# A change to a kernel

A Trainium2 kernel in raw Bass. Each change is traced through the code before it is run; then its result is given, and at the end why.

## The inputs

From the reference program:

~~~python
D_MODEL = 1024
BATCH = 1
SEQ = 256
DEPTH = 2
GRID_W = 64
D_MIX = D_MODEL
GROUP_W = D_MIX // 4
HEAD_DIM = 64
CONV_A_WIDTH = 31
GQA_HEADS = GROUP_W // HEAD_DIM
GQA_KV_HEADS = 2
CHUNK = 128
SGU_GROUPS = GROUP_W // HEAD_DIM
SGU_GROUP_DIM = GROUP_W // SGU_GROUPS
MLA_HEADS = GROUP_W // HEAD_DIM
MLA_Q_LORA = 3 * D_MODEL // 16
MLA_KV_LORA = D_MODEL // 8
MLA_NOPE = 64
MLA_ROPE = 32
MLA_V = GROUP_W // MLA_HEADS
Q_BLOCK = 128
ROPE_THETA = 10000.0
D_FF = 2816
FFN_CONV_WIDTH = 3
DEEPNORM_ALPHA = (2 * DEPTH) ** 0.25
DEEPNORM_BETA = (8 * DEPTH) ** -0.25
LN_EPS = 1e-5
RMS_EPS = 1e-6
SPLIT_SIZES = (2 * GROUP_W,
               GQA_HEADS * HEAD_DIM,
               GQA_KV_HEADS * HEAD_DIM,
               GQA_KV_HEADS * HEAD_DIM,
               2 * GROUP_W,
               MLA_Q_LORA,
               MLA_KV_LORA,
               MLA_ROPE)
D_IN_PROJ = sum(SPLIT_SIZES)
FFN_RESIDUAL = 0.5
SSD_HEADS = 16
SSD_HEAD_DIM = 64
SSD_GROUPS = 2
BLOCK = 128
def setup_inputs(seed=0):
    out = dict(first_inputs(seed))
    for name, value in second_inputs(seed + 1).items():
        if name != "x":
            out[name + "_2"] = value
    return out
def setup_inputs(seed=0):
    import zlib
    import numpy as np
    out = dict(_drawn_inputs(seed))
    spreads = {}
    factors = {'conv_a_b': 6.826,
     'ln_a_g': 8.0,
     'ln_a_b': 8.0,
     'qk_norm_q': 8.0,
     'qk_norm_k': 8.0,
     'sgu_ln_g': 8.0,
     'sgu_ln_b': 8.0,
     'sgu_b': 8.0,
     'mla_q_norm': 8.0,
     'mla_kv_norm': 8.0,
     'ffn_conv_b': 5.047,
     'mem_norm_2': 7.318,
     'mem_knorm_2': 8.0,
     'ssd_conv_b_2': 3.876,
     'attn_bqkv_2': 4.558,
     'attn_qnorm_2': 7.924,
     'attn_knorm_2': 8.0,
     'attn_sinks_2': 117.503,
     'attn_bo_2': 4.145,
     'xattn_norm_2': 8.0,
     'xattn_qnorm_2': 8.0}
    for name, (base, spread) in spreads.items():
        noise = np.random.default_rng([zlib.crc32(name.encode()), seed]).standard_normal(out[name].shape)
        drawn = base * np.exp(spread * noise) if base else spread * noise
        out[name] = __import__('jax').numpy.asarray(drawn.astype(out[name].dtype))
    for name, factor in factors.items():
        out[name] = (out[name] * factor).astype(out[name].dtype)
    return out
~~~

## The kernel

This version passes the check below. Parts that the changes do not touch are left out, as marked.

~~~python
from contextlib import ExitStack
import numpy as np
import concourse.bass as bass
from concourse import mybir
ALU = mybir.AluOpType
ACT = mybir.ActivationFunctionType
F32 = mybir.dt.float32
F32R = mybir.dt.float32r
AX_X = mybir.AxisListType.X
P = 128
T = 256
TT = T // P
D = 1024
KT = D // P
# ... lines 15 to 18 left out
UNIT = 2048
RING = 3
# ... lines 21 to 26 left out
MEM_HEADS = 4
# ... lines 28 to 43 left out
def constants():
    cols, total = constant_columns()
# ... lines 46 to 91 left out
    at, w = cols["mla_rot"]
# ... lines 93 to 103 left out
    pick = np.zeros((16, 16, P))
    for h in range(16):
        pick[h, h] = 1.0
# ... lines 107 to 119 stand in the diff
        groups.append([(f"ffn_conv_w{l}a", 88)])
        groups.append([(f"ffn_conv_w{l}b", 44), (f"ffn_conv_b{l}", 44)])
    where = {}
    for g, rows in enumerate(groups):
# ... lines 124 to 128 left out
    return len(groups), where
RAW_UNITS = {"mla0": "m0.mv", "mla1": "m1.mv", "pool": "spo3"}
# ... lines 131 to 135 left out
def weight_units():
    units = [(f"mem{j}", 1) for j in range(8)]
# ... lines 138 to 151 left out
    for n, (name, dmas) in enumerate(units):
        landed[n % RING] += 16 * dmas
        raw = name in RAW_UNITS
# ... lines 155 to 160 left out
    def next(self, sem, k=1):
        key = id(sem)
        self.value[key] = self.value.get(key, 0) + k
        if self.turn is None:
            return self.value[key]
        assert key in self.per, "a semaphore that the loop doesn't declare"
        return self.turn * self.per[key] + self.value[key]
# ... lines 168 to 179 left out
    def claim(self, bank, name):
        self.fills[bank] += 1
        assert name not in self.of, name
        self.of[name] = (bank, self.fills[bank])
        return self.fills[bank]
# ... lines 185 to 218 left out
def mixed_block_kernel(nc, inp, consts, mem_dram, out, upto=None):
    cols, ncols = constant_columns()
    ngroups, prow = parameter_rows()
    place = weight_units()
    names = Names()
    with ExitStack() as ctx:
        def sb(name, shape, dt=F32):
            return ctx.enter_context(nc.sbuf_tensor(name, shape, dt))
        def sem(name):
            return ctx.enter_context(nc.semaphore(name))
        bank = [ctx.enter_context(nc.psum_tensor(f"bank{b}", [P, HALF], F32)) for b in range(8)]
        raw = sb("raw", [P, RING, UNIT])
# ... lines 231 to 240 left out
        con = sb("con", [P, cols["pick"][0]])
        par = sb("par", [P, ngroups, P])
        wide = sb("wide", [P, 2, D])
        st = sb("st", [P, 64])
        eps = sb("eps", [P, 2])
        bn = sb("bn", [P, TT, 2, 6])
        mv = sb("mv", [P, TT, 2])
        sd = sb("sd", [P, TT])
# ... lines 249 to 256 left out
        work = sb("work", [P, WORK])
        top = {}
# ... lines 259 to 328 left out
        x_raw = carve("xat", KT, T)
        x_sq = carve("xat", KT, T)
        x_sd = carve("xat", 4, T, at=0)
        x_q = x_raw
        mem_k = carve("mem", KT, T, at=WORK - 4096)
        mem_v = carve("mem", TT, D, at=WORK - 2048)
        assert max(top["swa"], top["xat"]) <= WORK - 4096
        stage = carve("start", ngroups, P)
        memx = carve("start", TT, D)
        ident = con[:, cols["ident"][0]:cols["ident"][0] + P]
        def cst(name):
            a, w = cols[name]
            return con[:, a:a + w]
        def par_col(name, i=0):
            g, at, _ = prow[name]
            return par[:, g, at + i:at + i + 1]
# ... lines 345 to 349 left out
        mem_ready = sem("mem_ready")
        mem_out = sem("mem_out")
        mem_in = sem("mem_in")
# ... lines 353 to 359 stand in the diff
        x_in = sem("x_in")
        memx_in = sem("memx_in")
        wide_in = sem("wide_in")
# ... lines 363 to 365 left out
        z_ready = sem("z_ready")
        sd_ready = sem("sd_ready")
        var_ready = sem("var_ready")
# ... lines 369 to 376 left out
        norm_ready = sem("norm_ready")
# ... lines 378 to 397 left out
        vec_step = sem("vec_step")
# ... lines 399 to 401 left out
        RESIDUAL = {("mix_norm_2", l): (f"ffn1.{l}", 0.5) for l in range(2)}
        RESIDUAL |= {("xattn_norm_2", 0): ("ssd.out", 1.0), ("xattn_norm_2", 1): ("swa.out", 1.0)}
        RESIDUAL |= {("ffn2_norm_2", l): (f"xo{l}", 1.0) for l in range(2)}
# ... lines 405 to 414 stand in the diff
                    src = inp["ffn_conv_w"][int(name[-2])].rearrange("k (j p) -> (k j) p", p=P)
                    src = src[0:88] if name[-1] == "a" else src[88:132]
                elif name.startswith("ffn_conv_b"):
                    src = inp["ffn_conv_b"][int(name[-1])].rearrange("(j p) -> j p", p=P)
                elif name == "ssd_conv_w_2":
                    src = inp[key][0].rearrange("k (j p) -> (k j) p", p=P)
                elif name in ("qk_norm_q", "qk_norm_k", "attn_qnorm_2", "attn_knorm_2"):
                    for e in range(2):
                        loads.append((stage[at:at + n, g, 64 * e:64 * e + 64], inp[key]))
                    continue
                elif name == "mla_q_norm":
                    for l in range(2):
                        loads.append((stage[at + 2 * l:at + 2 * l + 1, g, :], inp[key][l:l + 1, 0:P]))
                        loads.append((stage[at + 2 * l + 1:at + 2 * l + 2, g, 0:64], inp[key][l:l + 1, P:192]))
                    continue
                elif name == "attn_bqkv_2":
                    src = inp[key][0, 0:1280].rearrange("(j p) -> j p", p=P)
                elif len(inp[key].shape) == 1:
                    src = inp[key].rearrange("(j p) -> j p", p=P)
                else:
# ... lines 435 to 441 stand in the diff
            SMALL_AT[phase] = at
        split_order = [name for name in place if place[name][3] is not None]
        def split_waits(q):
            n, slot, value, _ = place[split_order[q]]
# ... lines 446 to 471 left out
        def _(pe):
            seen = Count()
            mm = pe.matmul
            def claim(b, name):
                n = names.claim(b, name)
                if n >= 2:
                    pe.wait_ge(bank_drained[b], n - 1)
                return bank[b]
            def taken(name):
                b, n = names.of[name]
                pe.wait_ge(bank_drained[b], n)
# ... lines 483 to 487 left out
            def raw_weights(name):
                _, slot, value, _ = place[name]
# ... lines 490 to 519 left out
            def pair_fm(unit, b, name):
                w = weights(unit, (KT, 256))
                dst = claim(b, name)
                first = First()
# ... lines 524 to 526 left out
            def pair_tm(unit, b, name):
                w = weights(unit, (KT, 256))
                dst = claim(b, name)
                first = First()
# ... lines 531 to 533 left out
            def turn(src, tag):
                for b in range(4):
                    claim(b, f"{tag}.t{b}")
                for tt in range(TT):
                    pe.wait_ge(z_ready, seen.next(z_ready))
# ... lines 539 to 547 left out
            def out_rows(units, tag, bias=None):
# ... lines 549 to 556 left out
                for u, unit in enumerate(units):
                    pe.wait_ge(act_split, seen.next(act_split))
                    w = weights(unit, (2, D))
                    first = First()
                    end = u == len(units) - 1
                    for tt in range(TT):
                        for r in range(2):
                            for h in range(2):
                                b = 4 + 2 * tt + h
                                for p, (s, v) in enumerate(PASSES):
                                    ins = first(mm(bank[b][:, :], act[s][:, u % 2, r, P * tt:P * tt + P],
                                                   w[v][:, r, HALF * h:HALF * h + HALF],
                                                   start=u == 0 and r == 0 and p == 0 and bias is None,
                                                   stop=end and r == 1 and p == 2))
# ... lines 571 to 597 stand in the diff
                claim(b, f"{tag}.ms{h}")
                for c in range(2):
                    ins = mm(bank[b][:, 0:T], cst("mean256"), sq[:, 2 * h + c, :], start=c == 0, stop=c == 1)
                ins.then_inc(bank_full[b], 1)
# ... lines 602 to 604 left out
            def ffn_any(tag, prev):
                turned(prev)
                have = seen.next(act_split, 0)
                unit_names = [n for n, _ in ffn_units(tag)]
# ... lines 609 to 612 left out
                def up_pair(k, b, turns):
                    w = split_unit(k, turns, KT)
                    first = First()
# ... lines 616 to 626 left out
                def down(k, c, turns, last=False):
                    pe.wait_ge(act_split, have + c + 1 if turns is None else turns * 2 + have + c + 1)
                    w = split_unit(k, turns, 2)
                    first = First()
# ... lines 631 to 658 left out
            def attention(heads, tag, prob=prob):
# ... lines 660 to 668 left out
                def transposes(h, d):
# ... lines 670 to 672 left out
                    for s in range(TT):
                        for t in range(TT):
                            if P * s >= d["keys"][t]:
                                continue
                            dst = T * s + P * t - (P if s and d["keys"][0] < T else 0)
# ... lines 678 to 704 left out
            def mixer(l):
# ... lines 706 to 712 left out
                first = First()
# ... lines 714 to 722 left out
                first = First()
# ... lines 724 to 736 left out
                pe.wait_ge(norm_ready, seen.next(norm_ready))
# ... lines 738 to 748 left out
                first = First()
# ... lines 750 to 812 left out
            def ssd():
# ... lines 814 to 855 left out
                first = First()
                for k in range(4):
# ... lines 858 to 860 left out
                    src = mix[:, 8 + 2 * k:10 + 2 * k, :]
# ... lines 862 to 902 left out
            def swa():
# ... lines 904 to 907 left out
                first = First()
                pe.wait_ge(small_in, SMALL_AT["swa"])
                for tt in range(TT):
                    dst = bank[2][:, 256 * tt:256 * tt + 256]
# ... lines 912 to 922 left out
                pe.wait_ge(norm_ready, seen.next(norm_ready))
# ... lines 924 to 933 left out
                pe.wait_ge(norm_ready, seen.next(norm_ready, 4))
# ... lines 935 to 939 left out
            def xattn(l):
# ... lines 941 to 946 left out
                pe.wait_ge(norm_ready, seen.next(norm_ready, 4))
# ... lines 948 to 953 left out
        def _(act):
            seen = Count()
            def step(ins):
                ins.then_inc(act_step, 1)
                act.wait_ge(act_step, seen.next(act_step))
            def full(name):
                b, n = names.of[name]
                act.wait_ge(bank_full[b], n)
                return bank[b]
            def taken(name):
                b, n = names.of[name]
                act.wait_ge(bank_drained[b], n)
            def drained(name, ins):
                ins.then_inc(bank_drained[names.of[name][0]], 1)
            def copy(dst, src):
                return act.activation(dst, src, ACT.Copy)
            split_next = [0]
            def split():
                q = split_next[0]
                split_next[0] += 1
                slot, value, begun, n = split_waits(q)
                act.wait_ge(landed[slot], value)
                if begun is not None:
                    act.wait_ge(unit_passed, begun)
                copy(w_hi[:, q % RING, 0:n], raw[:, slot, 0:n]).then_inc(hi_ready, 1)
            def split_in_loop(tag, k, turn):
# ... lines 980 to 983 left out
                copy(w_hi[:, q % RING, :], raw[:, slot, :]).then_inc(hi_ready, 1)
            def take_stream(tag, gain, bias=None):
                for b in range(4):
                    full(f"{tag}.t{b}")
                    for j in range(2):
                        k = 2 * b + j
                        ins = act.activation((xt_hi if bias is None else xt_raw)[:, k, :],
                                             bank[b][:, T * j:T * j + T], ACT.Identity,
                                             scale=gain(k), bias=0.0 if bias is None else bias(k))
                    ins.then_inc(xhi_ready, 1)
            def out_rows(units):
# ... lines 995 to 1023 stand in the diff
                    if 1 <= j <= 4:
                        b = full(f"memk{j - 1}")
                        drained(f"memk{j - 1}", copy(mem_k[:, 2 * j - 2:2 * j, :], b[:, :]))
# ... lines 1027 to 1041 stand in the diff
            def deviation(tag, h):
                b = full(f"{tag}.ms{h}")
                drained(f"{tag}.ms{h}", act.activation(x_sd[:, h, :], b[:, 0:T], ACT.Sqrt, bias=eps[:, 1:2]))
            def norm(tag, l):
                if tag in ("mix", "ffn"):
                    for tt in range(TT):
                        act.wait_ge(var_ready, seen.next(var_ready))
                        act.activation(sd[:, tt:tt + 1], mv[:, tt, 1:2], ACT.Sqrt,
                                       bias=eps[:, 0:1]).then_inc(sd_ready, 1)
                    if (tag, l) == ("ffn", 1):
                        return
                    take_stream(f"{tag}{l}", lambda k: par_col(f"ln_{tag}_g", KT * l + k),
                                lambda k: par_col(f"ln_{tag}_b", KT * l + k))
# ... lines 1055 to 1057 left out
            def rms_of_stream(tag, l):
                for tt in range(TT):
                    if (tag, l) == ("ffn1_norm_2", 0):
                        act.wait_ge(var_ready, seen.next(var_ready))
# ... lines 1062 to 1065 left out
                    act.activation(sd[:, tt:tt + 1], st[:, tt:tt + 1], ACT.Sqrt, scale=1.0 / D,
                                   bias=eps[:, 1:2]).then_inc(sd_ready, 1)
# ... lines 1068 to 1116 left out
            def attention(heads, tag, prob=prob):
                def result(h):
                    d = heads[h]
                    if d["last"]:
                        g = sum(e["last"] for e in heads[:h])
                        b = full(f"{tag}.o{g}")
                        if len(d["v"]) == 2:
                            drained(f"{tag}.o{g}", copy(mix[:, d["tile"]:d["tile"] + 2, :], b[:, :]))
                        else:
                            drained(f"{tag}.o{g}", copy(mix[:, d["tile"], :], b[:, 0:T]))
                for h, d in enumerate(heads):
                    act.wait_ge(max_ready, seen.next(max_ready))
                    b = full(f"{tag}.s{h}")
                    for t in range(TT):
                        at, n = d["at"][t], d["keys"][t]
                        src = b if d["slope"] is None else prob[:, h % prob.shape[1], :]
# ... lines 1133 to 1137 left out
                    else:
                        act.activation(sinkexp[:, h % 2, :], nmax[:, h % 2, :], ACT.Exp,
                                       bias=w_sink[:, 0, h:h + 1]).then_inc(exp_ready, 1)
# ... lines 1141 to 1147 left out
            def turned_probs(h, heads, tag):
                b = full(f"{tag}.p{h}")
                n = sum(heads[h]["keys"])
                drained(f"{tag}.p{h}", copy(prob_t[:, h % 2, 0:n], b[:, 0:n]))
            def mixer(l):
# ... lines 1153 to 1160 left out
                drained(f"{t}.q", copy(g_raw[:, 0:2, :], b[:, :]))
# ... lines 1162 to 1164 left out
                drained(f"{t}.kv", copy(g_v[:, :, :], b[:, T:2 * T]))
# ... lines 1166 to 1177 left out
                drained(f"{t}.cq", copy(m_c[0:64, 1, :], b[0:64, T:2 * T]))
# ... lines 1179 to 1181 left out
                drained(f"{t}.ckv", copy(m_kr[64:96, :], b[64:96, T:2 * T]))
                b = full(f"{t}.qms")
                drained(f"{t}.qms", act.activation(g_sd[:, 0:2, :], b[:, :], ACT.Sqrt, bias=eps[:, 1:2]))
                b = full(f"{t}.kms")
                drained(f"{t}.kms", act.activation(g_sd[:, 2, :], b[:, 0:T], ACT.Sqrt, bias=eps[:, 1:2]))
# ... lines 1187 to 1193 left out
                drained(f"{t}.cms", act.activation(m_sd[:, 1, :], b[:, T:2 * T], ACT.Sqrt, scale=1.0 / 128,
                                                   bias=eps[:, 1:2]))
                act.wait_ge(var_ready, seen.next(var_ready))
                act.activation(sd[:, 0:TT], mv[:, :, 1], ACT.Sqrt, bias=eps[:, 0:1]).then_inc(sd_ready, 1)
# ... lines 1198 to 1212 left out
                for j in range(2):
                    ins = act.activation(mix[:, j, :], a_acc[:, j, :], ACT.Silu, scale=par_col("ln_a_g", 2 * l + j),
                                         bias=par_col("ln_a_b", 2 * l + j))
# ... lines 1216 to 1219 left out
            def ssd():
# ... lines 1221 to 1244 left out
                for k in range(4):
# ... lines 1246 to 1253 left out
                    drained(f"sp{k}", ins)
                for tt in range(TT):
                    for h in range(2):
                        b = full(f"sxt{tt}{h}")
                        drained(f"sxt{tt}{h}", copy(s_xtok[:, tt, HALF * h:HALF * h + HALF], b[:, :]))
                b = full("sbt")
                drained("sbt", copy(s_btok[:, :, :], b[:, 0:2 * P]))
# ... lines 1261 to 1269 left out
                for g in range(2):
                    b = full(f"sst{g}")
                    drained(f"sst{g}", copy(s_state[:, g, :], b[:, :]))
# ... lines 1273 to 1275 left out
                for tt in range(TT):
# ... lines 1277 to 1283 left out
                    act.activation(st[:, 16 + 2 * tt:18 + 2 * tt], st[:, 8 + 2 * tt:10 + 2 * tt], ACT.Sqrt,
                                   scale=1.0 / HALF, bias=eps[:, 1:2]).then_inc(sd_ready, 1)
# ... lines 1286 to 1296 left out
            def swa():
                def projected(j):
                    b = full(f"w{j}")
                    for e in range(2):
                        k = 2 * j + e
                        ins = act.activation(w_raw[:, k, :], b[:, T * e:T * e + T], ACT.Identity,
                                             bias=par_col("attn_bqkv_2", k))
# ... lines 1304 to 1307 left out
                def deviation_of(j):
                    b = full(f"wms{j}")
                    drained(f"wms{j}", act.activation(w_sq[:, 2 * j:2 * j + 2, :], b[:, :], ACT.Sqrt,
                                                      bias=eps[:, 1:2]))
# ... lines 1312 to 1316 left out
                drained("wv", copy(w_v[:, :, :], b[:, :]))
# ... lines 1318 to 1320 left out
                for kt in range(2):
                    b = full(f"wk{kt}")
                    drained(f"wk{kt}", copy(w_k[:, 2 * kt:2 * kt + 2, :], b[:, :]))
# ... lines 1324 to 1331 left out
            def xattn(l):
                split()
                for j in range(5):
                    if j < 3:
                        split()
                    if j < 4:
                        b = full(f"xq{l}.{j}")
                        drained(f"xq{l}.{j}", copy(x_raw[:, 2 * j:2 * j + 2, :], b[:, :]))
# ... lines 1340 to 1348 left out
        def _(dve):
            seen = Count()
            def step(ins):
                ins.then_inc(vec_step, 1)
                dve.wait_ge(vec_step, seen.next(vec_step))
            def full(name):
                b, n = names.of[name]
                dve.wait_ge(bank_full[b], n)
                return bank[b]
            def taken(name):
                b, n = names.of[name]
                dve.wait_ge(bank_drained[b], n)
            def drained(name, ins):
                ins.then_inc(bank_drained[names.of[name][0]], 1)
            def stt(out, in0, scalar, in1, op0, op1):
                return dve.scalar_tensor_tensor(out=out, in0=in0, scalar=scalar, in1=in1, op0=op0, op1=op1)
# ... lines 1365 to 1367 left out
                return ap.unsqueeze(1).broadcast_to([ap.shape[0], n, ap.shape[1]])
            def over(ap, n):
                return ap.unsqueeze(2).broadcast_to([ap.shape[0], ap.shape[1], n])
# ... lines 1371 to 1376 stand in the diff
                slot, _, _, n = split_waits(q)
                dve.wait_ge(hi_ready, q + 1)
                tt_(w_lo[:, q % RING, 0:n], raw[:, slot, 0:n], w_hi[:, q % RING, 0:n].bitcast(F32),
                    ALU.subtract).then_inc(unit_split, 1)
            def split_in_loop(tag, k, turn):
# ... lines 1382 to 1384 left out
                tt_(w_lo[:, q % RING, :], raw[:, slot, :], w_hi[:, q % RING, :].bitcast(F32),
                    ALU.subtract).then_inc(unit_split, 1)
            def split_operand(side, src):
                step(dve.tensor_copy(act_hi[:, side, :, :], src))
                tt_(act_lo[:, side, :, :], src, act_hi[:, side, :, :].bitcast(F32),
                    ALU.subtract).then_inc(act_split, 1)
            def out_rows(units, written):
                def pair(u):
                    written[u]()
                    if u >= 2:
                        dve.wait_ge(unit_passed, place[units[u - 2]][0] + 2)
# ... lines 1396 to 1405 stand in the diff
                    if biased:
                        part = slice(2 * b, 2 * b + 2)
                        step(dve.tensor_copy(xt_hi[:, part, :], xt_raw[:, part, :]))
                        ins = tt_(xt_lo[:, part, :], xt_raw[:, part, :], xt_hi[:, part, :].bitcast(F32), ALU.subtract)
                    else:
                        for j in range(2):
                            k = 2 * b + j
                            ins = stt(xt_lo[:, k, :], bank[b][:, T * j:T * j + T], gain(k),
                                      xt_hi[:, k, :].bitcast(F32), ALU.mult, ALU.subtract)
                    drained(f"{tag}.t{b}", ins)
            def stats(tt, src):
                for h in range(2):
                    ins = dve.bn_stats(bn[:, tt, h, :], src[:, HALF * h:HALF * h + HALF])
                step(ins)
                dve.bn_aggr(mv[:, tt, :], bn[:, tt, :, :]).then_inc(var_ready, 1)
            def center_scale(tt, dst, src):
# ... lines 1422 to 1437 stand in the diff
                dve.memset(eps[:, 1:2], RMS_EPS)
                dve.memset(a_pad[:, :, :], 0.0)
                dve.memset(zero[:, :], 0.0).then_inc(ready, 1)
                for tt in range(TT):
                    dve.wait_ge(sd_ready, seen.next(sd_ready))
# ... lines 1443 to 1462 stand in the diff
                    b = full(f"{name}.{tt}{h}")
                    part = x[:, tt, HALF * h:HALF * h + HALF]
                    if factor is None:
                        ins = stt(part, part, ALPHA, b[:, :], ALU.mult, ALU.add)
                    else:
                        ins = stt(part, b[:, :], factor, part, ALU.mult, ALU.add)
                    drained(f"{name}.{tt}{h}", ins)
            def norm(tag, l):
                if tag in ("mix", "ffn"):
                    dve.wait_ge(x_done, seen.next(x_done))
                    for tt in range(TT):
# ... lines 1474 to 1476 left out
                        stats(tt, x[:, tt, :])
                    if (tag, l) == ("ffn", 1):
                        dve.wait_ge(wide_in, 32 * 5)
                        for tt in range(TT):
                            step(center_scale(tt, z[:, tt, :], x[:, tt, :]))
                            step(tt_(z[:, tt, :], z[:, tt, :], wide[:, 0, :], ALU.mult))
                            tt_(x[:, tt, :], z[:, tt, :], wide[:, 1, :], ALU.add).then_inc(wide_used, 1)
                        dve.wait_ge(wide_used, 4 + TT)
# ... lines 1485 to 1490 stand in the diff
                    dve.memset(st[:, 32:33], 0.0).then_inc(var_ready, 1)
                    dve.memset(st[:, 33:34], 0.0).then_inc(var_ready, 1)
                else:
                    for tt in range(TT):
                        residual(tag, l, tt)
                for tt in range(TT):
                    dve.wait_ge(sd_ready, seen.next(sd_ready))
# ... lines 1498 to 1508 stand in the diff
                    b, n = names.of[f"{tag}.g{c}"]
                    dve.wait_ge(bank_drained[b], n if turn is None else turn + n)
                    b, n = names.of[f"{tag}.u{c}"]
# ... lines 1512 to 1527 left out
            def convffn(l):
# ... lines 1529 to 1531 left out
                def taps(c, name, dst, tile0, turn):
                    dve.wait_ge(center_ready, seen.next(center_ready))
                    b, n = names.of[name]
                    for g, side in ((wa, 0), (wb, 1)):
                        for j in range(2):
# ... lines 1537 to 1539 left out
                            src = bank[b][:, T * j:T * j + T - 1] if side == 0 else bank[b][:, T * j + 1:T * j + T]
# ... lines 1541 to 1605 left out
            def mixer(l):
# ... lines 1607 to 1615 left out
                for j in range(2):
                    dve.tensor_scalar(a_acc[:, j, :], a_pad[:, j, 0:T], par[:, g, j:j + 1],
                                      par_col("conv_a_b", 2 * l + j), ALU.mult, ALU.add).then_inc(vec_step, 1)
                done = seen.next(vec_step, 2)
                for tap0 in range(1, TAPS_A, 6):
                    with dve.Fori(0, 3, 1) as i:
                        for k in range(2):
                            for j in range(2):
                                dve.wait_ge(vec_step, i * 4 + done - 1 + 2 * k + j)
# ... lines 1625 to 1627 left out
                    done = seen.next(vec_step, 12)
                    split()
                dve.wait_ge(vec_step, done)
# ... lines 1631 to 1635 left out
                stt(g_raw[:, 2, :], g_raw[:, 2, :], par_col("qk_norm_k", l), g_sd[:, 2, :],
                    ALU.mult, ALU.mult).then_inc(norm_ready, 1)
                dve.wait_ge(norm_ready, seen.next(norm_ready))
# ... lines 1639 to 1644 left out
                ins.then_inc(var_ready, 1)
# ... lines 1646 to 1652 left out
                dve.wait_ge(sd_ready, seen.next(sd_ready))
# ... lines 1654 to 1695 left out
            def ssd():
# ... lines 1697 to 1717 left out
                stt(s[1], s[0], -1.0, s[0], ALU.mult, ALU.min).then_inc(dt_step, 1)
# ... lines 1719 to 1792 left out
                for tt in range(TT):
                    dve.wait_ge(sd_ready, seen.next(sd_ready))
# ... lines 1795 to 1799 left out
                    ins.then_inc(z_ready, 1)
# ... lines 1801 to 1810 left out
            def swa():
# ... lines 1812 to 1816 left out
                for j in (4, 0, 1, 2, 3):
# ... lines 1818 to 1820 left out
                    step(dve.reciprocal(w_sq[:, 2 * j:2 * j + 2, :], w_sq[:, 2 * j:2 * j + 2, :]))
                    gain = par_col("attn_qnorm_2" if j < 4 else "attn_knorm_2")
                    stt(w_q[:, 2 * j:2 * j + 2, :], w_raw[:, 2 * j:2 * j + 2, :], gain, w_sq[:, 2 * j:2 * j + 2, :],
                        ALU.mult, ALU.mult).then_inc(norm_ready, 1)
                seen.next(norm_ready, 5)
                attention(attention_heads("swa", dict(q=w_q, k=w_k, v=w_v, tile=0)), "w", w_prob)
                def outputs(u):
                    return lambda: [taken(f"w.o{2 * u + j}") for j in range(2)]
                out_rows([f"swaout{j}" for j in range(4)], [outputs(u) for u in range(4)])
# ... lines 1830 to 1836 stand in the diff
                         [lambda u=u: taken(f"x{l}.o{u}") for u in range(4)])
            def store():
                for tt in range(TT):
# ... lines 1840 to 1843 left out
        def _(pool):
            seen = Count()
            def step(ins):
                ins.then_inc(pool_step, 1)
                pool.wait_ge(pool_step, seen.next(pool_step))
            def full(name):
                b, n = names.of[name]
                pool.wait_ge(bank_full[b], n)
            def load_wide(gain, bias):
                for i, src in enumerate((gain, bias)):
                    pool.dma_start(wide[:, i, :], src.partition_broadcast(P)).then_inc(wide_in, 16)
                seen.next(wide_in, 32)
            def apply_wide(next_load):
                pool.wait_ge(wide_in, seen.next(wide_in, 0))
                for tt in range(TT):
                    pool.wait_ge(z_ready, seen.next(z_ready))
# ... lines 1860 to 1867 left out
            def start():
                load_wide(inp["ln_in_g"], inp["ln_in_b"])
                seen.next(z_ready, TT)
                pool.wait_ge(mem_ready, 4)
# ... lines 1872 to 1905 left out
            def ssd():
# ... lines 1907 to 1912 left out
                for k, w in enumerate(POOL_WINDOWS):
                    b, n = names.of[f"sp{k}"]
                    pool.wait_ge(bank_drained[b], n)
                    src, bufs, shift = p_u, (p_a, p_b), 1
                    while shift < w:
                        dst = bufs[0]
                        step(pool.tensor_tensor(out=dst[:, :, POOL_PAD:], in0=src[:, :, POOL_PAD:],
                                                in1=src[:, :, POOL_PAD - shift:POOL_PAD + T - shift], op=ALU.add))
                        src, bufs, shift = dst, bufs[::-1], 2 * shift
# ... lines 1922 to 1939 left out
            def swa():
                full("w4")
                pool.dma_start(w_bias[0:1, 0:D], inp["attn_bo_2"][0:1, :]).then_inc(small_in, 16)
                pool.dma_start(w_bias[0:1, D:D + 256], inp["attn_bqkv_2"][0:1, 1280:1536]).then_inc(small_in, 16)
# ... lines 1944 to 1954 left out
        def _(sp):
# ... lines 1956 to 1962 left out
            def turn_for(name):
                n = place[name][0]
                if n >= RING:
                    before = order[n - RING]
                    if before in RAW_UNITS:
                        b, k = names.of[RAW_UNITS[before]]
                        sp.wait_ge(bank_full[b], k)
                    else:
                        sp.wait_ge(unit_split, place[before][3] + 1)
                return landed[place[name][1]]
            def columns(name, w, c0, n):
                s = turn_for(name)
                sp.dma_start(slot(name, n), source(w, c0, n)).then_inc(s, 16)
            def rows(name, w, r0, nr=2):
                s = turn_for(name)
# ... lines 1978 to 1989 stand in the diff
                    columns(f"in{l}.{j}", w, 256 * j, 256)
                columns(f"in{l}.6", w, 1536, 256)
                columns(f"in{l}.7", w, 1728, 160)
                name = f"mla{l}"
                s, k = turn_for(name), place[name][1]
                sp.dma_start(raw[:, k, 0:384], inp["mla_w_uq"][l, 0:P, :]).then_inc(s, 16)
                sp.dma_start(raw[0:64, k, 384:768], inp["mla_w_uq"][l, P:192, :]).then_inc(s, 16)
                sp.dma_start(raw[:, k, 768:1280], inp["mla_w_ukv"][l]).then_inc(s, 16)
                sp.dma_start(raw[:, k, 1280:1792].rearrange("p (g q) -> p g q", g=4),
# ... lines 1999 to 2001 left out
            def stream_ffn(tag, w_up, w_down):
                up = w_up.rearrange("(k p) n -> p k n", p=P)
                down = w_down.rearrange("(r p) n -> p r n", p=P)
                _, s0, _, q0 = place[f"{tag}.gate0"]
                columns(f"{tag}.gate0", w_up, 0, 256)
                columns(f"{tag}.up0", w_up, DFF, 256)
                def load(k, i, dst_rows, src):
                    s = (s0 + k) % RING
                    sp.wait_ge(unit_split, q0 + k - RING + 1 if i is None else i * 6 + q0 + k - RING + 1)
                    sp.dma_start(raw[:, s, :].rearrange("p (a b) -> p a b", a=dst_rows), src).then_inc(landed[s], 16)
# ... lines 2012 to 2044 left out
            def store():
                columns("spare", inp["mem_wkv_2"], 0, 256)
                for tt in range(TT):
                    for h in range(2):
                        b, n = names.of[f"ffn2.1.{tt}{h}"]
                        sp.wait_ge(bank_drained[b], n)
                    sp.dma_start(out[0, P * tt:P * tt + P, :], x[:, tt, :]).then_inc(stored, 16)
                sp.wait_ge(stored, 16 * TT)
# ... lines 2053 to 2063 left out
def build(nc, arrays, upto=None):
    inp = {n: nc.dram_tensor(f"in_{n}", arrays[f"in_{n}"].shape, F32, kind="ExternalInput").ap() for n in INPUTS}
    consts = nc.dram_tensor("in_constants", arrays["in_constants"].shape, F32, kind="ExternalInput").ap()
# ... lines 2067 to 2078 left out
~~~

## The check

Each version is built for the chip and then run in the instruction-level simulator with its race detector on. The run must end, and the outputs must be finite and agree with the reference within bounds. A version can fail by a data race, a semaphore race, a deadlock, NaN or inf, wrong values, a read of memory that it has not written, or a refusal by the build. The simulator fills memory that was never written with NaN and refuses most reads of bytes that still belong to an earlier tile.

## Change 1, to the kernel above

~~~diff
--- before.py
+++ after.py
@@ -107,13 +107,11 @@
     put("pick", pick.reshape(16, 2048))
     return c
 def parameter_rows():
-    groups = [[("ln_in_g", 8), ("ln_in_b", 8), ("mem_norm_2", 8), ("mem_knorm_2", 2), ("xattn_qnorm_2", 4),
-               ("mla_kv_norm", 2), ("mla_q_norm", 4), ("qk_norm_q", 2), ("qk_norm_k", 2),
-               ("attn_qnorm_2", 1), ("attn_knorm_2", 1), ("attn_bqkv_2", 10),
-               ("ln_a_g", 4), ("ln_a_b", 4), ("conv_a_b", 4), ("ssd_norm_2", 8), ("pool_scale_2", 8)]]
-    for l in range(2):
-        groups.append([(f"conv_a_w{l}", 62)])
-    groups.append([("ln_mix_g", 16), ("ln_mix_b", 16), ("ln_ffn_g", 16), ("ln_ffn_b", 16)])
+    groups = [[("ln_in_g", 8), ("ln_in_b", 8), ("mem_norm_2", 8), ("mem_knorm_2", 2)]]
+    groups.append([("conv_a_w0", 62), ("xattn_qnorm_2", 4), ("mla_kv_norm", 2), ("mla_q_norm", 4), ("qk_norm_q", 2),
+                   ("qk_norm_k", 2), ("attn_qnorm_2", 1), ("attn_knorm_2", 1), ("attn_bqkv_2", 10),
+                   ("ln_a_g", 4), ("ln_a_b", 4), ("conv_a_b", 4), ("ssd_norm_2", 8), ("pool_scale_2", 8)])
+    groups.append([("conv_a_w1", 62), ("ln_mix_g", 16), ("ln_mix_b", 16), ("ln_ffn_g", 16), ("ln_ffn_b", 16)])
     groups.append([("ffn1_norm_2", 16), ("mix_norm_2", 16), ("xattn_norm_2", 16), ("ffn2_norm_2", 16),
                    ("ssd_conv_b_2", 12), ("ssd_conv_w_2", 48)])
     for l in range(2):
@@ -353,7 +351,9 @@
         unit_passed = sem("unit_passed")
         bank_full = [sem(f"bank_full{b}") for b in range(8)]
         bank_drained = [sem(f"bank_drained{b}") for b in range(8)]
+        ident_in = sem("ident_in")
         const_in = sem("const_in")
+        early_in = sem("early_in")
         stage_in = sem("stage_in")
         stage_clear = sem("stage_clear")
         ready = sem("ready")
@@ -405,10 +405,12 @@
         RESIDUAL |= {("ffn1_norm_2", 1): ("ffn2.0", 0.5), ("store", 0): ("ffn2.1", 0.5)}
         RESIDUAL |= {("mix", l): (f"m{l}.out", None) for l in range(2)}
         RESIDUAL |= {("ffn", l): (f"conv{l}", None) for l in range(2)}
-        def stage_loads():
+        def stage_loads(early):
             loads = []
             for name, (g, at, n) in prow.items():
                 key = name
+                if early != (g == 0):
+                    continue
                 if name.startswith("conv_a_w"):
                     src = inp["conv_a_w"][int(name[-1])].rearrange("k (j p) -> (k j) p", p=P)
                 elif name.startswith("ffn_conv_w"):
@@ -435,7 +437,7 @@
                     src = inp[key].rearrange("l (j p) -> (l j) p", p=P)
                 loads.append((stage[at:at + n, g, :], src))
             return loads
-        STAGE_DMAS = len(stage_loads())
+        EARLY_DMAS, STAGE_DMAS = len(stage_loads(True)), len(stage_loads(False))
         SMALL_AT, at = {}, 0
         for phase, n in (("m0", 3), ("m1", 3), ("ssd", 3), ("swa", 3)):
             at += 16 * n
@@ -571,27 +573,30 @@
                                 if end and r == 1:
                                     ins.then_inc(bank_full[b], 1)
             def start():
-                pe.wait_ge(const_in, 16)
+                pe.wait_ge(ident_in, 16)
                 pe.wait_ge(ready, 1)
-                pe.wait_ge(stage_in, 16 * STAGE_DMAS)
-                for g in range(ngroups):
-                    b = g // 4
-                    if g % 4 == 0:
-                        claim(b, f"par{b}")
-                    ins = pe.transpose(bank[b][:, P * (g % 4):P * (g % 4) + P], stage[:, g, :], ident)
-                    if g % 4 == 3 or g == ngroups - 1:
-                        ins.then_inc(bank_full[b], 1)
+                def turn_parameters(b, first, groups):
+                    claim(b, f"par{first}")
+                    for i, g in enumerate(groups):
+                        ins = pe.transpose(bank[b][:, P * i:P * i + P], stage[:, g, :], ident)
+                    ins.then_inc(bank_full[b], 1)
+                pe.wait_ge(early_in, 16 * EARLY_DMAS)
+                turn_parameters(0, 0, range(1))
                 turn(memx, "mem")
                 turned("mem")
                 for j in range(4):
                     pair_fm(f"mem{j}", j % 2, f"memk{j}")
                 for j in range(4):
                     pair_tm(f"mem{4 + j}", 2 + j % 2, f"memv{j}")
-                wide_norm("mem", mem_k, x_sq)
+                    if j == 0:
+                        pe.wait_ge(const_in, 16)
+                    if j < 3:
+                        mean_squares("mem", x_sq, j)
+                pe.wait_ge(stage_in, 16 * STAGE_DMAS)
+                turn_parameters(0, 1, range(1, 5))
+                turn_parameters(1, 5, range(5, ngroups))
+                mean_squares("mem", x_sq, 3)
                 turn(z, "x0")
-            def wide_norm(tag, raw, sq):
-                for h in range(4):
-                    mean_squares(tag, sq, h)
             def mean_squares(tag, sq, h):
                 pe.wait_ge(sq_ready, seen.next(sq_ready))
                 b = 4 + h % 2
@@ -995,29 +1000,25 @@
                 for _ in range(units):
                     split()
             def start():
-                act.dma_start(con[:, :], consts[:, 0:cols["pick"][0]]).then_inc(const_in, 16)
+                act.dma_start(con[:, 0:P], consts[:, 0:P]).then_inc(ident_in, 16)
                 act.wait_ge(stage_clear, 1)
-                for dst, src in stage_loads():
-                    act.dma_start(dst, src).then_inc(stage_in, 16)
+                for dst, src in stage_loads(True):
+                    act.dma_start(dst, src).then_inc(early_in, 16)
                 act.wait_ge(ready, 1)
                 act.wait_ge(memx_in, 16)
+                act.dma_start(con[:, P:], consts[:, P:cols["pick"][0]]).then_inc(const_in, 16)
                 for tt in range(TT):
                     step(act.activation(z[:, tt, :], memx[:, tt, :], ACT.Square, accum_out=st[:, tt:tt + 1]))
                     act.activation(st[:, 2 + tt:3 + tt], st[:, tt:tt + 1], ACT.Sqrt, scale=1.0 / D,
                                    bias=eps[:, 1:2]).then_inc(sd_ready, 1)
-                for _ in range(2):
-                    split()
-                for b in range(3):
-                    full(f"par{b}")
-                    n = min(4, ngroups - 4 * b)
-                    drained(f"par{b}", copy(par[:, 4 * b:4 * b + n, :], bank[b][:, 0:P * n]))
-                for b in range(3):
-                    taken(f"par{b}")
+                def take_parameters(first, n):
+                    b = full(f"par{first}")
+                    drained(f"par{first}", copy(par[:, first:first + n, :], b[:, 0:P * n]))
+                    taken(f"par{first}")
+                take_parameters(0, 1)
+                split()
                 take_stream("mem", lambda k: par_col("mem_norm_2", k))
-                for tt in range(TT):
-                    act.wait_ge(var_ready, seen.next(var_ready))
-                    act.activation(sd[:, tt:tt + 1], mv[:, tt, 1:2], ACT.Sqrt,
-                                   bias=eps[:, 0:1]).then_inc(sd_ready, 1)
+                split()
                 for j in range(9):
                     if j < 8:
                         split()
@@ -1027,15 +1028,20 @@
                     elif j > 4:
                         b = full(f"memv{j - 5}")
                         drained(f"memv{j - 5}", copy(mem_v[:, :, 256 * (j - 5):256 * (j - 5) + 256], b[:, :]))
-                wide_norm("mem", mem_k)
+                    if j == 3:
+                        for tt in range(TT):
+                            act.wait_ge(var_ready, seen.next(var_ready))
+                            act.activation(sd[:, tt:tt + 1], mv[:, tt, 1:2], ACT.Sqrt,
+                                           bias=eps[:, 0:1]).then_inc(sd_ready, 1)
+                    if 4 <= j < 8:
+                        taken(f"memk{j - 4}")
+                        squares(mem_k, j - 4)
+                    if 5 <= j < 8:
+                        deviation("mem", j - 5)
+                take_parameters(1, 4)
+                take_parameters(5, ngroups - 5)
+                deviation("mem", 3)
                 take_stream("x0", lambda k: par_col("ln_in_g", k), lambda k: par_col("ln_in_b", k))
-            def wide_norm(tag, raw):
-                for h in range(4):
-                    if tag == "mem":
-                        taken(f"memk{h}")
-                    squares(raw, h)
-                for h in range(4):
-                    deviation(tag, h)
             def squares(raw, h):
                 act.activation(x_sq[:, 2 * h:2 * h + 2, :], raw[:, 2 * h:2 * h + 2, :],
                                ACT.Square).then_inc(sq_ready, 1)
@@ -1371,6 +1377,7 @@
             def two(ap):
                 return ap.rearrange("p (a b) -> p a b", a=2)
             split_next = [0]
+            split_late = []
             def split():
                 q = split_next[0]
                 split_next[0] += 1
@@ -1396,10 +1403,11 @@
                     split_operand(u % 2, mix[:, 2 * u:2 * u + 2, :])
                 pair(0)
                 pair(1)
-                for u in range(len(units)):
+                for u in range(len(units) - 1):
                     split()
                     if u + 2 < len(units):
                         pair(u + 2)
+                split_late.append(True)
             def take_stream(tag, gain, biased=False):
                 for b in range(4):
                     dve.wait_ge(xhi_ready, seen.next(xhi_ready))
@@ -1422,16 +1430,13 @@
                 dve.wait_ge(sd_ready, seen.next(sd_ready))
                 step(dve.reciprocal(rs[:, tt:tt + 1], sd[:, tt:tt + 1]))
                 return dve.tensor_scalar(dst, src, mv[:, tt, 0:1], rs[:, tt:tt + 1], ALU.subtract, ALU.mult)
-            def wide_norm(tag, raw, dst, gain):
-                for h in range(4):
-                    if tag != "mem" and h < 2:
-                        split()
-                    taken(f"{tag}.ms{h}")
-                    step(dve.reciprocal(x_sd[:, h, :], x_sd[:, h, :]))
-                    for c in range(2):
-                        k = 2 * h + c
-                        ins = stt(dst[:, k, :], raw[:, k, :], gain(c), x_sd[:, h, :], ALU.mult, ALU.mult)
-                    ins.then_inc(mem_ready if tag == "mem" else norm_ready, 1)
+            def head_norm(tag, h, raw, dst, gain, done):
+                taken(f"{tag}.ms{h}")
+                step(dve.reciprocal(x_sd[:, h, :], x_sd[:, h, :]))
+                for c in range(2):
+                    k = 2 * h + c
+                    ins = stt(dst[:, k, :], raw[:, k, :], gain(c), x_sd[:, h, :], ALU.mult, ALU.mult)
+                ins.then_inc(done, 1)
             def start():
                 dve.memset(stage[:, :, :], 0.0).then_inc(stage_clear, 1)
                 dve.memset(eps[:, 0:1], LN_EPS)
@@ -1443,20 +1448,27 @@
                     step(dve.reciprocal(rs[:, tt:tt + 1], st[:, 2 + tt:3 + tt]))
                     dve.tensor_scalar(memx[:, tt, :], memx[:, tt, :], rs[:, tt:tt + 1], None,
                                       ALU.mult).then_inc(z_ready, 1)
-                for tt in range(TT):
-                    dve.wait_ge(x_in, 16 * TT)
-                    stats(tt, x[:, tt, :])
-                for _ in range(2):
+                taken("par0")
+                split()
+                take_stream("mem", lambda k: par_col("mem_norm_2", k))
+                split()
+                for j in range(8):
                     split()
-                for b in range(3):
-                    taken(f"par{b}")
-                take_stream("mem", lambda k: par_col("mem_norm_2", k))
-                for tt in range(TT):
-                    center_scale(tt, z[:, tt, :], x[:, tt, :]).then_inc(z_ready, 1)
-                for _ in range(8):
-                    split()
-                wide_norm("mem", mem_k, mem_k, lambda c: par_col("mem_knorm_2", c))
+                    if j == 2:
+                        for tt in range(TT):
+                            dve.wait_ge(x_in, 16 * TT)
+                            stats(tt, x[:, tt, :])
+                    if j == 3:
+                        for tt in range(TT):
+                            center_scale(tt, z[:, tt, :], x[:, tt, :]).then_inc(z_ready, 1)
+                    if j >= 5:
+                        memory_key(j - 5)
                 take_stream("x0", None, biased=True)
+                memory_key(3)
+                taken("par1")
+                taken("par5")
+            def memory_key(h):
+                head_norm("mem", h, mem_k, mem_k, lambda c: par_col("mem_knorm_2", c), mem_ready)
             def residual(tag, l, tt):
                 name, factor = RESIDUAL[tag, l]
                 for h in range(2):
@@ -1485,6 +1497,8 @@
                         return
                     for tt in range(TT):
                         center_scale(tt, z[:, tt, :], x[:, tt, :]).then_inc(z_ready, 1)
+                    split_late.pop()
+                    split()
                     take_stream(f"{tag}{l}", None, biased=True)
                     return
                 if (tag, l) == ("ffn1_norm_2", 0):
@@ -1498,11 +1512,13 @@
                     step(dve.reciprocal(rs[:, tt:tt + 1], sd[:, tt:tt + 1]))
                     dve.tensor_scalar(z[:, tt, :], x[:, tt, :], rs[:, tt:tt + 1], None,
                                       ALU.mult).then_inc(z_ready, 1)
+                split_late.pop()
+                split()
                 take_stream(f"{tag}{l}", lambda k: par_col(tag, KT * l + k))
             def after_ffn(tag):
                 split_next[0] += 6 * TURNS
                 if split_next[0] < len(split_order):
-                    split()
+                    split_late.append(True)
             def ffn(kind, l):
                 tag = f"{kind}.{l}"
                 def chunk(c, turn):
@@ -1830,7 +1846,10 @@
             def xattn(l):
                 split()
                 split()
-                wide_norm(f"xn{l}", x_raw, x_q, lambda c: par_col("xattn_qnorm_2", 2 * l + c))
+                for h in range(MEM_HEADS):
+                    if h < 2:
+                        split()
+                    head_norm(f"xn{l}", h, x_raw, x_q, lambda c: par_col("xattn_qnorm_2", 2 * l + c), norm_ready)
                 seen.next(norm_ready, 4)
                 attention(attention_heads("mem", dict(q=x_q, k=mem_k, v=mem_v)), f"x{l}")
                 out_rows([f"xo{l}.{j}" for j in range(4)],
@@ -1978,12 +1997,19 @@
                 sp.dma_start(raw[:, place[name][1], 0:nr * w.shape[1]].rearrange("p (r n) -> p r n", r=nr),
                              w[r0:r0 + nr * P, :].rearrange("(r p) n -> p r n", p=P)).then_inc(s, 16)
             def start():
-                for tt in range(TT):
-                    if tt == 0:
-                        sp.dma_start(memx[:, :, :], inp["mem_2"][0].rearrange("(t p) d -> p t d", p=P)).then_inc(memx_in, 16)
-                    sp.dma_start(x[:, tt, :], inp["x"][0, P * tt:P * tt + P, :]).then_inc(x_in, 16)
+                sp.dma_start(memx[:, :, :], inp["mem_2"][0].rearrange("(t p) d -> p t d", p=P)).then_inc(memx_in, 16)
+                late, sent = stage_loads(False), 0
                 for j in range(8):
                     columns(f"mem{j}", inp["mem_wkv_2"], 256 * j, 256)
+                    if j == 2:
+                        for tt in range(TT):
+                            sp.dma_start(x[:, tt, :], inp["x"][0, P * tt:P * tt + P, :]).then_inc(x_in, 16)
+                        sp.wait_ge(stage_clear, 1)
+                    if j >= 2:
+                        upto_row = STAGE_DMAS * (j - 1) // 6
+                        for dst, src in late[sent:upto_row]:
+                            sp.dma_start(dst, src).then_inc(stage_in, 16)
+                        sent = upto_row
             def mixer(l):
                 w = inp["w_in"][l]
                 for j in range(6):
~~~

### Trace

1. The hunks in order.
- `parameter_rows`: regroups the rows of `stage` and `par`; `ngroups` drops by one.
- Semaphores: adds `ident_in` and `early_in`.
- `stage_loads(early)`: divides the loads at g == 0.
- PE `start`: group 0 is transposed first into bank 0; groups 1-4 (bank 0) and 5.. (bank 1) move after the memory projections. `mean_squares` 0-2 move between the `memv` pairs (banks 4, 5).
- ACT `start`: divides the constant load; interleaves `squares` (writes `x_sq`) and `deviation` (writes `x_sd`) with the `memk`/`memv` drains; takes late parameters after.
- DVE: `split_late`, one split moved from `out_rows` and `after_ffn` into the norms; `head_norm` replaces `wide_norm`; `start` is interleaved.
- SP: `x` and the late stage loads are issued from j = 2 on.

2. Parameter layout. The groups are four, plus two for each l, so 8 (formerly 9). Group 1 has 62+4+2+4+2+2+1+1+10+4+4+4+8+8 = 116 rows; group 2 has 62+64 = 126; group 3 has 64+12+48 = 124. All fit 128. `conv_a_w0` and `conv_a_w1` stay in groups 1 and 2 at row 0, which `par[:, g, j:j+1]` needs. `range(1, 5)` gives 4 × 128 = 512 fp32, one bank; `range(5, 8)` gives 384. `take_parameters(5, ngroups - 5)` copies 3. This agrees.

3. Banks. Bank 0 fills: par0, mem.t0, memk0, memk2, par1, x0.t0 (1 to 6). Bank 1: mem.t1, memk1, memk3, par5, x0.t1. Each claim waits `bank_drained[b] >= n - 1`, and each name is drained once: par and memk by ACT, `mem.t` and `x0.t` by DVE. par1 as fill 5 waits for the memk2 drain (4), and x0.t0 waits for the par1 drain. Banks 4 and 5: ms0 and ms2, ms1 and ms3. No claim runs early.

4. Does `split_late.pop()` ever meet an empty list? `RESIDUAL` maps ("mix", l) to `m{l}.out`, so the first norm with a pop follows an `out_rows`, which appends. `after_ffn` appends before the norms that follow an FFN. ("ffn", 1) returns before the pop, and ("ffn1_norm_2", 0), which has no residual, pops that entry. Each append meets one pop. The phase order itself is left out, but this reading fits the printed keys.

5. Is a split now missing for someone? `start` on DVE does 1 + 1 + 8 = 10, as 2 + 8 before: eight memory units and two ahead. `xattn` does 2 + 2 + 3 and one late. The delayed split is a unit beyond those of `out_rows`, so the residual that the norm waits for does not need it. This closes.

6. Start-up waits. SP at mem3 waits for the split of mem0; DVE does that after `taken("par0")`, which needs `early_in`, which needs only `stage_clear`. ACT at j == 3 waits `var_ready`; DVE raises it in `stats` at its j == 2, after x, which SP issues at its j == 2. DVE at j == 3 then waits `sd_ready` from ACT. `memory_key(3)` needs ms3, which PE computes before `turn(z)`. No cycle shows.

7. Who shares bytes with `stage` for its longer life? `stage = carve("start", ngroups, P)` takes 8 × 128 = 1024 columns of `work`, followed by `memx`. `x_sd = carve("xat", 4, T, at=0)` takes 4 × 256 = 1024 columns at offset 0. That `at` is an offset in `work` follows from `mem_k = carve("mem", KT, T, at=WORK - 4096)` and the assert against `WORK - 4096`. The body of `carve` is left out; with `top = {}` and no `at`, `stage` as the first printed piece of "start" begins at 0. Then `x_sd[:, h, :]` is the bytes of `stage[:, 2h:2h+2, :]`.

8. Before the change this overlap was harmless: every group was transposed and its bank drained before `deviation` ran. Now the order is traced:
- ACT j = 5: `squares(mem_k, 1)`, then `deviation("mem", 0)` writes columns 0-255, which are groups 0 and 1.
- ACT j = 6: `deviation` 1 writes groups 2 and 3.
- ACT j = 7: `deviation` 2 writes groups 4 and 5.
- PE reads groups 1-7 only after memv3, `mean_squares` 2 and `stage_in`.

So ACT writes over parameter rows that PE has not yet transposed, unless something makes ACT wait.

9. Does a wait order the two sides? `deviation` waits only `bank_full` for ms h. For h = 0 that comes from PE after memv0, long before `turn_parameters(0, 1, ...)`. ACT never waits `stage_in`, and its `full("par1")` comes after the loop. For h = 0 the write even precedes the read for certain: ms2 reclaims bank 4, so PE waits for the drain by `deviation` 0. For h = 1 and h = 2, PE's last needs are `sq_ready` for squares 2, issued before `deviation` 1, and the memk drains; nothing orders the transposes of groups 2-5 against those ACT writes.

10. The DMA side. SP sends late loads in six parts at j = 2 to 7, all into groups 1 and up, on `stage_in`. The only waiter is PE, after memv3. ACT's write of group 1's bytes does not itself wait `stage_in`; an issued DMA has landed only when its semaphore has its full count, as the Trainium skill's DMA page states. DVE's `reciprocal` on `x_sd` (`memory_key(0)` at j = 5) touches the same bytes too.

11. `x_sq` and the live `memx`: `squares` starts after `memk0` is drained, and memk follows the `mem` transposes, so `memx` has been read. Whether `x_sq` also meets `stage` depends on omitted carve lines. The constants load takes `con[:, 0:P]` as the identity; its column is in an omitted line. `mean256` is guarded by `const_in` before the first `mean_squares`.

12. Weighing. The most serious finding is the aliasing of `x_sd` with `stage`: unordered ACT writes against stage DMAs and PE reads, on every schedule unordered. Wrong parameter columns (for example `conv_a_w0`) or NaN-free garbage would follow, but the race detector meets the unordered accesses first. The doubt that remains is the omitted body of `carve`. The forecast is a data race on `work`.

Verdict before the run: it fails with a data race (chance of passing: 17 in 100).

### Result

The version failed with a data race.

~~~text
RaceCondition: Single-core race (core 0)
READ(work) without proper synchronization with prior op WRITE(work) which is DVE instruction #36, but this READ is only synchronized with DVE instructions through #35.
Prior Instruction I-9180 : DVE Reciprocal wait:S[bank_drained4]>=1 out=[dt.float32@work_set:[[15104, 128], [1, 256]]] in=[dt.float32@work_set:[[15104, 128], [1, 256]]]  update:S[vec_step]++1
Current Instruction I-492 :  PE Matmult wait:S[bank_drained0]>=4 out=[dt.float32@bank0_set:[[512, 128], [1, 128]]] in=[dt.float32@con_set:[[2976, 128], [1, 128]], dt.float32@work_set+128:[[15104, 128], [1, 128]]] start_tensor_calc=True stop_tensor_calc=True is_transpose=True tile_size=(128, 128) tile_position=(0, 0) 
~~~

## Trying a fix

Steps 7 to 9 found it. The Reciprocal I-9180 at `work` 0-255 is `x_sd[:, 0, :]` in `memory_key(0)`; the transpose I-492 at `work_set+128` is `stage[:, 1, :]` under par1. Live `stage` needs bytes outside `x_sd`; the late `memory_key(3)` likewise should precede the x0 hand-over.

~~~diff
--- before.py
+++ after.py
@@ -332,6 +332,6 @@
         mem_v = carve("mem", TT, D, at=WORK - 2048)
         assert max(top["swa"], top["xat"]) <= WORK - 4096
+        memx = carve("start", TT, D)
         stage = carve("start", ngroups, P)
-        memx = carve("start", TT, D)
         ident = con[:, cols["ident"][0]:cols["ident"][0] + P]
         def cst(name):
@@ -1464,6 +1464,6 @@
                     if j >= 5:
                         memory_key(j - 5)
+                memory_key(3)
                 take_stream("x0", None, biased=True)
-                memory_key(3)
                 taken("par1")
                 taken("par5")
~~~

`memx` takes columns 0-2047, dead once `mem` is transposed, and `stage` 2048-3071, clear of `x_sd`. `x_raw` must avoid `x_sd`, so `x_sq`, carved after it, likely starts at 3072 or later. `memory_key(3)` needs only ms3, which precedes x0 on PE and ACT, so no cycle forms. The total stays 3072 columns. The risks are the left-out body of `carve` and a second fault in the moved splits, together smaller than the case for passing. Chance of passing: 77 in 100.

The patched version passed the check.

The pass confirms that `stage` at columns 2048 to 3071 ends the overlap with `x_sd`; it is a cure, and the late transposes stay late (not run on a chip). Moving `memory_key(3)` ahead of `take_stream("x0", None, biased=True)` was not tested alone. No message asked for it, so that it "should precede the x0 hand-over" is not shown: it is a precaution against later writers in left-out lines, and it gives up a small piece of the change's interleaving. The place of `x_sq` was also inferred from left-out lines.

## Why change 1 failed

Deciding rule, from the message: a read must be ordered after a prior write of its bytes. Before the change, PE transposed all groups and ACT drained them to `par` before any `deviation`, so the overlap was safe. A chip would be harmed: the Trainium skill's overview page says that the engines run in parallel and synchronize only through semaphores, so parameter rows could be overwritten before their transpose. Making PE wait for the reciprocal would order the reported pair and keep the fault, because the transpose could then read `x_sd` values in place of parameters; the late loads and reads need bytes of their own, or the writes must come before the loads or after the reads.

The trace in hindsight. Steps 7 to 10 decided it; step 10 named the very write, "DVE's `reciprocal` on `x_sd`".

Step 12 is false where it puts "unordered ACT writes against stage DMAs and PE reads, on every schedule unordered". For h = 0 the ACT write and PE's read are ordered, as step 9 found: PE's claim for ms2 waits for `bank_drained4` at 1. The reported unordered writer is DVE.

Step 7 inferred the base of `stage` from the omitted `carve`; `work+128` for group 1 settles it. The message also settles step 11's identity doubt: the transpose reads `con` with no offset. Step 4 rested partly on an omitted phase order; the patched version keeps those lines and passes. The trace named no second separate fault, and the runs showed none.

To carry over. When a change keeps a staging buffer live past later phases, list every carve of the same bytes, including one placed with `at=0`, and check that each engine's other writes there are ordered before the loads or after the delayed reads. A write ordered between a load and its read is no race, but it still destroys the data.
